# A change to a kernel

A Trainium2 kernel in raw Bass. Each change is traced through the code before it is run; then its result is given, and at the end why.

## The inputs

From the reference program:

~~~python
D_MODEL = 2048
BATCH = 1
SEQ = 512
DEPTH = 1
CHUNK = 64
N_MIXERS = 2
HEAD_DIM = 128
N_HEADS = D_MODEL // HEAD_DIM
Q_BLOCK = 128
POOL_WINDOWS = (2, 4, 8, 16)
N_POOL_GROUPS = len(POOL_WINDOWS)
POOL_GROUP = D_MODEL // N_POOL_GROUPS
D_FF = -(-8 * D_MODEL // (3 * 256)) * 256
N_FOX_LAYERS = (DEPTH + N_MIXERS - 1) // N_MIXERS
N_POOL_LAYERS = DEPTH // N_MIXERS
RMS_EPS = 1e-6
NEG_INF = -1e30
kernel_name = "fox_pool_hybrid_encoder"
_drawn_inputs = setup_inputs
def setup_inputs(seed: int = 0) -> dict:
    key = jax.random.key(seed)
    ks = jax.random.split(key, 13)
    f32 = jnp.float32
    D = D_MODEL
    x = jax.random.normal(ks[0], (BATCH, SEQ, D), f32)
    mix_norm_g = 1.0 + 0.02 * jax.random.normal(ks[1], (DEPTH, D), f32)
    ffn_norm_g = 1.0 + 0.02 * jax.random.normal(ks[2], (DEPTH, D), f32)
    fox_w_in = jax.random.normal(ks[3], (N_FOX_LAYERS, D, 3 * D + N_HEADS), f32) * D ** -0.5
    fox_b_f = 2.0 + 0.5 * jax.random.normal(ks[4], (N_FOX_LAYERS, N_HEADS), f32)
    fox_q_norm_g = 1.0 + 0.02 * jax.random.normal(ks[5], (N_FOX_LAYERS, HEAD_DIM), f32)
    fox_k_norm_g = 1.0 + 0.02 * jax.random.normal(ks[6], (N_FOX_LAYERS, HEAD_DIM), f32)
    fox_w_out = jax.random.normal(ks[7], (N_FOX_LAYERS, D, D), f32) * D ** -0.5
    pool_w = jax.random.normal(ks[8], (N_POOL_LAYERS, N_POOL_GROUPS, POOL_GROUP, POOL_GROUP), f32) * POOL_GROUP ** -0.5
    pool_b = 0.01 * jax.random.normal(ks[9], (N_POOL_LAYERS, D), f32)
    pool_scale = 1.0 + 0.02 * jax.random.normal(ks[10], (N_POOL_LAYERS, D), f32)
    ffn_w_gate_up = jax.random.normal(ks[11], (DEPTH, D, 2 * D_FF), f32) * D ** -0.5
    ffn_w_down = jax.random.normal(ks[12], (DEPTH, D_FF, D), f32) * D_FF ** -0.5
    return {"x": x, "mix_norm_g": mix_norm_g, "ffn_norm_g": ffn_norm_g,
            "fox_w_in": fox_w_in, "fox_b_f": fox_b_f, "fox_q_norm_g": fox_q_norm_g,
            "fox_k_norm_g": fox_k_norm_g, "fox_w_out": fox_w_out,
            "pool_w": pool_w, "pool_b": pool_b, "pool_scale": pool_scale,
            "ffn_w_gate_up": ffn_w_gate_up, "ffn_w_down": ffn_w_down}
def setup_inputs(seed=0):
    import zlib
    import numpy as np
    out = dict(_drawn_inputs(seed))
    spreads = {}
    factors = {'mix_norm_g': 4.2, 'ffn_norm_g': 4.006, 'fox_q_norm_g': 7.391, 'fox_k_norm_g': 8.0}
    for name, (base, spread) in spreads.items():
        noise = np.random.default_rng([zlib.crc32(name.encode()), seed]).standard_normal(out[name].shape)
        drawn = base * np.exp(spread * noise) if base else spread * noise
        out[name] = __import__('jax').numpy.asarray(drawn.astype(out[name].dtype))
    for name, factor in factors.items():
        out[name] = (out[name] * factor).astype(out[name].dtype)
    return out
~~~

## The kernel

This version passes the check below. Parts that the changes do not touch are left out, as marked.

~~~python
from contextlib import ExitStack
import numpy as np
import concourse.bass as bass
from concourse import mybir
P = 128
F32 = mybir.dt.float32
F32R = mybir.dt.float32r
ALU = mybir.AluOpType
ACT = mybir.ActivationFunctionType
AX = mybir.AxisListType
EPS = 1e-6
NEG_INF = -1e30
BIG = 3.0e38
def encoder_layer(nc, x, mix_g, ffn_g, w_in, b_f, g_q, g_k, w_out, w_gu, w_down, y):
    S, D = x.shape
    NH = b_f.shape[1]
    HD = g_q.shape[1]
    FF = w_down.shape[0]
# ... lines 19 to 22 left out
    CW = 512
    HW = S // 2
    ND = D // CW
    NP = FF // CW
# ... lines 27 to 30 left out
    B_OUT, B_FFN = 4 * NH, 4 * NH + 4 * ND
# ... lines 32 to 34 left out
    BLOCKS = [8, 7, 7]
    FIRST = [0, 8, 15]
    R_DOWN = NP
    NR = NP + 2 * len(BLOCKS)
    ROUND_K = [8] * NP + [k for k in BLOCKS for _ in range(2)]
    BASE = [sum(2 * k for k in ROUND_K[:r]) for r in range(NR + 1)]
    UNITS = [(r, g, j) for r in range(NR) for g in range(2) for j in range(ROUND_K[r])]
    NU = len(UNITS)
    LANDED, HI_COUNT, T_COUNT = [], [], []
    in_slot, his, ts = [0] * 4, 0, 0
    for n, (r_, g_, j_) in enumerate(UNITS):
        in_slot[n % 4] += 32
        LANDED.append(in_slot[n % 4])
        T_COUNT.append(ts)
        his += 1 + g_
        ts += g_
# ... lines 51 to 54 left out
    dram_x1 = nc.dram_tensor("x1_scratch", (ND, P, NT, CW), F32, kind="Internal").ap()
    ctx = ExitStack()
    with ctx:
        def at(name, offset, shape, dt=F32):
            return nc.alloc_sbuf_tensor_at(name, shape, dt, offset=offset)
        def sem(name):
            return ctx.enter_context(nc.semaphore(name))
        AREA_A = 16512
        AREA_W = AREA_A + 8 * 14336
# ... lines 64 to 69 stand in the diff
        qT_lo, kT_lo = work_r[:, 1024:1536], work_r[:, 1536:2048]
        v_hi = work_r[:, 2048:2560].rearrange("p (t c) -> p t c", t=NT)
        v_lo = work_r[:, 2560:3072].rearrange("p (t c) -> p t c", t=NT)
        pT_hi, pT_lo = work_r[:, 3072:3072 + SW], work_r[:, 4352:4352 + SW]
        work = at("work", AREA_A + 22528, [P, 2 * SW])
        prob, bias_t = work[:, 0:SW], work[:, SW:2 * SW]
        qk_raw = at("qk_raw", AREA_A + 32768, [P, NT, 2 * HD])
        c_key = at("c_key", AREA_A + 36864, [P, S])
        causal = at("causal", AREA_A + 38912, [P, S])
        causal_r = at("causal_r", AREA_A + 40960, [P, S], F32R)
        junk_dve = at("junk_dve", AREA_A + 43008, [P, 2, HD])
        wf_raw = at("wf_raw", AREA_A + 44032, [P, NK, NH])
        z = at("z", AREA_A + 45056, [P, NT, NH])
        z_abs = at("z_abs", AREA_A + 45312, [P, NT, NH])
        z_log = at("z_log", AREA_A + 45568, [P, NT, NH])
        logf = at("logf", AREA_A + 45824, [P, NT, NH])
        logf_hi = at("logf_hi", AREA_A + 46080, [P, NT, NH], F32R)
        logf_lo = at("logf_lo", AREA_A + 46336, [P, NT, NH], F32R)
        c_rows = at("c_rows", AREA_A + 46592, [NH, S])
        gain_rows = at("gain_rows", AREA_A + 48640, [2 * NK + 2, P])
        act_t = at("act_t", AREA_A + 49152, [P, KG, 2, KU, S], F32R)
        w_raw = at("w_raw", AREA_W, [P, 2, KU, CW])
        w_lo = at("w_lo", AREA_W + 16384, [P, 2, KU, CW], F32R)
        w_hi = at("w_hi", AREA_W + 32768, [P, 2, KU, CW], F32R)
        f_raw = at("f_raw", AREA_W, [P, 4, 4, CW])
        f_lo = at("f_lo", AREA_W, [P, 4, 4, CW], F32R)
        f_hi = at("f_hi", AREA_W + 32768, [P, 3, 4, CW], F32R)
        fa_x = at("fa_x", AREA_W + 32768 + 16384, [P, 8, HW])
        rows = at("rows", AREA_S, [P, ND, NT, CW])
        c_neg = at("c_neg", AREA_S, [P, 2, CW])
        fa_first = at("fa_first", AREA_S, [P, 8, HW])
        fa_a = at("fa_a", AREA_S + 8192, [P, 8, HW])
        c_one = at("c_one", AREA_S + 8192, [P, 2, CW])
# ... lines 103 to 115 left out
        junk_act = small("junk_act", [P, 2, CW])
# ... lines 117 to 140 left out
        G = [ctx.enter_context(nc.psum_tensor(f"gemm{i}", [P, CW], F32)) for i in range(4)]
        X = [ctx.enter_context(nc.psum_tensor(f"aux{i}", [P, CW], F32)) for i in range(4)]
        bank_a, bank_b, bank_c, bank_d = X[0:2], G[0:2], G[2:4], X[2:4]
        x_ld = [sem(f"x_loaded{d}") for d in range(ND)]
# ... lines 145 to 167 left out
        c_done, crow_read, ccol_read = sem("c_done"), sem("crow_read"), sem("ccol_read")
        c_stored, ckey_ld = sem("c_stored"), sem("ckey_loaded")
        bias_step, bias_done = sem("bias_step"), sem("bias_done")
        oT_hi_done, oT_lo_done = sem("oT_hi_done"), sem("oT_lo_done")
# ... lines 172 to 178 stand in the diff
        rms2_done = sem("rms2_done")
        f_ld = [sem(f"f_loaded{s}") for s in range(4)]
        t_step, f_hi_done, f_lo_done = sem("t_step"), sem("f_hi_done"), sem("f_lo_done")
        unit_done, product_done = sem("unit_done"), sem("product_done")
        p1_read, p2_read, p3_read = sem("p1_read"), sem("p2_read"), sem("p3_read")
        p6_read, p5_read, p7_read, p4_read = (sem("p6_read"), sem("p5_read"),
                                              sem("p7_read"), sem("p4_read"))
        c22_done, c12_done = sem("c22_done"), sem("c12_done")
        silu_top, silu_bot, hidden_done = sem("silu_top"), sem("silu_bot"), sem("hidden_done")
        hidden_tr, hidden_read = sem("hidden_tr"), sem("hidden_read")
        forms_stored = [sem("forms_stored0"), sem("forms_stored1")]
# ... lines 190 to 197 stand in the diff
        y_cols = y.rearrange("(t p) (d c) -> d p t c", p=P, c=CW)
        rows_flat = rows[:].rearrange("p d t c -> p (d t c)")
        def landed(pair, j, in_proj):
            n = pair + j // 2 + 1
            return 48 * n if in_proj else 16 * n + 32 * (U_OUT // 2)
        def fixed(n):
            return isinstance(n, int)
        def wait_product(engine, r, second, nth):
            last = 7 if second else 5
            if nth == last:
# ... lines 208 to 213 stand in the diff
            second = BASE[r] + ROUND_K[r]
            for j in range(BLOCKS[b]):
                LOAD_AT[BASE[r] + 2 * j] = (b, 0, j)
                LOAD_AT[second + 1 - ROUND_K[r] % 2 + 2 * j] = (b, 1, j)
        assert len(LOAD_AT) == 2 * NSTEP
        for n in sorted(LOAD_AT):
            LOAD_NTH[LOAD_AT[n]] = len(LOAD_NTH)
        block = ctx.enter_context(nc.Block())
        @block.sync
        def _(sp):
            def load(pair, j, dst, src):
                if not (fixed(pair) and 2 * pair + j < 2):
                    sp.wait_ge(w_lo_done, 2 * (2 * pair + j - 1))
                sp.dma_start(dst, src).then_inc(w_ld[j % 2], 16)
            w_in_v = w_in[:, 0:3 * D].rearrange("(g k p) (s c) -> g p k s c", k=KU, p=P, c=D)
            w_out_v = w_out.rearrange("(g k p) (d c) -> d g p k c", k=KU, p=P, c=CW)
            def load_in(h, kg):
                for s in range(3):
                    load(2 * h, kg, w_raw[:, kg % 2, :, s * HD:(s + 1) * HD],
                         w_in_v[kg, :, :, s, bass.ts(h, HD)])
            def load_c(h):
                if not (fixed(h) and h == 0):
                    sp.wait_ge(bias_done, h)
                sp.dma_start(c_key[:], dram_c[bass.ds(h, 1), :].broadcast_to((P, S)))\
                    .then_inc(ckey_ld, 16)
            for d in range(ND):
                sp.dma_start(rows[:, d], x_cols[d]).then_inc(x_ld[d], 16)
                if d == 0:
                    sp.dma_start(wf_raw[:], w_in[:, 3 * D:3 * D + NH].rearrange("(k p) c -> p k c", p=P))\
# ... lines 243 to 249 left out
            sp.wait_ge(crow_read, 1)
            sp.dma_start(dram_c, c_rows[:]).then_inc(c_stored, 16)
            sp.wait_ge(c_stored, 16)
            load_c(0)
            load_c(1)
            with sp.Fori(2, NH) as h:
# ... lines 256 to 259 left out
            def store_x1(d):
                sp.wait_ge(bank_free, B_OUT + NT * (d + 1))
                sp.dma_start(dram_x1[d], rows[:, d]).then_inc(x1_stored[d], 16)
            for d in range(ND):
                for kg in range(KG):
                    load(U_OUT // 2, KG * d + kg, w_raw[:, kg % 2], w_out_v[d, kg])
                    if d == 0:
                        sp.wait_ge(oT_lo_done, 2 * kg + 2)
                        sp.dma_start(rows[:, kg], x_cols[kg]).then_inc(x_ld[kg], 16)
# ... lines 269 to 272 left out
            def load_forms(b, g, j):
                step = FIRST[b] + j
                sp.wait_ge(forms_stored[step % 2], 16 * (step // 2 + 1))
                if g == 0:
# ... lines 277 to 285 stand in the diff
                if n in (0, 1):
                    sp.wait_ge(w_lo_done, 2 * (U_OUT + 15 + n))
                elif n in (2, 3):
                    sp.wait_ge(slot_done, 4 * (U_OUT + 13 + n))
                else:
                    sp.wait_ge(unit_done, n - 3)
                if r < R_DOWN:
                    src, col = w_gu_v[j // 2, j % 2], r * CW
                else:
                    step = FIRST[(r - R_DOWN) // 2] + j
                    src, col = w_down_v[step // 2, step % 2], (r - R_DOWN) % 2 * CW
                if g == 0:
                    sp.dma_start(f_raw[:, s, 0:2], src[:, :, 0, col:col + CW]).then_inc(f_ld[s], 16)
                    sp.dma_start(f_raw[:, s, 2], src[:, 1, 1, col:col + CW]).then_inc(f_ld[s], 16)
                else:
                    for half in range(2):
                        sp.dma_start(f_raw[:, s, 2 * half:2 * half + 2], src[:, half, :, col:col + CW])\
                            .then_inc(f_ld[s], 16)
                if n == 3:
# ... lines 305 to 347 stand in the diff
        def _(pool):
            g = nc.gpsimd
            g.memset(ident[:], 0.0).then_inc(consts_step, 1)
# ... lines 351 to 357 left out
            def inv_rms(nth, steps, signals):
                pool.wait_ge(sum_done, nth)
                g.tensor_scalar(mean_t[:], ss_sum[:], 1.0 / D, EPS, ALU.mult, ALU.add)\
# ... lines 361 to 363 left out
            def factors(h, t):
# ... lines 365 to 367 left out
                g.tensor_scalar(mean_qk[:, t], ss_qk[:, t], rms_sq[:, t:t + 1], EPS,
                                ALU.mult, ALU.add).then_inc(fac_step, 1)
# ... lines 370 to 377 left out
            def bias(h):
# ... lines 379 to 386 left out
                for i in range(NT):
                    last = g.tensor_scalar(bias_t[:, OFF[i]:OFF[i] + P * (i + 1)],
                                           c_key[:, 0:P * (i + 1)], -1.0, c_query[:, i:i + 1],
                                           ALU.mult, ALU.add)
# ... lines 391 to 415 left out
                for t in range(3):
                    factors(h, t)
            factors(NH - 1, 3)
# ... lines 419 to 431 stand in the diff
            def three(out, a_hi, a_lo, b_hi, b_lo, first, last):
                mm(out, a_hi, b_hi, start=first, stop=False)
                mm(out, a_hi, b_lo, start=False, stop=False)
# ... lines 435 to 437 left out
            def rows_slot(bank, j, k0, t, first, last, width=CW, ks=range(KU), split=None):
                for k in ks:
                    if split:
                        split(k)
                    i = three(bank[:, 0:width],
                              a_hi(k0 + k)[:, bass.ts(t, P)], a_lo(k0 + k)[:, bass.ts(t, P)],
# ... lines 444 to 447 left out
            def transpose_rows(n0, kg):
                for i in range(KU):
                    if n0 + KU * kg + i >= KU:
                        pe.wait_ge(tr_lo, n0 + KU * kg + i - KU + 1)
                    for t in range(NT):
                        last = nc.tensor.transpose(X[i][:, bass.ts(t, P)], rows[:, kg, t, bass.ts(i, P)],
                                                   ident[:])
                    last.then_inc(tr_done, 1)
            def qk_transpose(h, t):
# ... lines 457 to 459 left out
                nc.tensor.transpose(X[0][:, bass.ts(t, P)], qk_raw[:, t, 0:HD], ident[:])
                i = nc.tensor.transpose(X[1][:, bass.ts(t, P)], qk_raw[:, t, HD:2 * HD], ident[:])
# ... lines 462 to 612 left out
            def free_p1(r, t):
                if r > 0:
                    pe.wait_ge(p6_read, 2 * (r - 1) + t + 1)
# ... lines 616 to 620 left out
            def free_p3(r, t):
                if r > 0:
                    pe.wait_ge(p4_read, 2 * (r - 1) + t + 1)
            def free_p5(r, t):
# ... lines 625 to 628 left out
                else:
                    pe.wait_ge(p5_read, 2 * (r - 1) + t + 1)
            def free_p6(r, t):
                pe.wait_ge(p1_read, 2 * r + t + 1)
            def free_p7(r, t):
                pe.wait_ge(p2_read, 2 * r + t + 1)
            def free_p4(r, t):
                pe.wait_ge(p3_read, 2 * r + t + 1)
            def hidden_transposes(r, i):
                if i == 0:
                    pe.wait_ge(hidden_done, 4 * r)
                    pe.wait_ge(p5_read, 2 * r)
                else:
                    pe.wait_ge(hidden_read, 4 * (r - 1) + 2)
                for half in range(2):
# ... lines 644 to 646 left out
                    last.then_inc(hidden_tr, 1)
# ... lines 648 to 673 left out
        def _(act):
# ... lines 675 to 709 left out
            def evac(h, t):
                act.wait_ge(slot_done, 4 * (KG * h + KG - 1) + t + 1)
                a.activation(v_hi[:, t], G[t][:, 2 * HD:QKV], ACT.Copy, scale=rms_x[:, t:t + 1])
                a.activation(qk_raw[:, t, :], G[t][:, 0:2 * HD], ACT.Copy).then_inc(evac_act, 1)
            def qk_split(h):
                act.wait_ge(qk_tr, h + 1)
                a.activation(qT_hi, X[0][:], ACT.Copy, scale=gain_q[:]).then_inc(qk_hi, 1)
# ... lines 717 to 724 left out
            def prob_split(h):
                for n, (bank, o, w) in enumerate(((X[1], 0, 512), (X[2], 512, 384), (X[3], 896, 384))):
                    act.wait_ge(pT_done, 3 * h + n + 1)
                    a.activation(pT_hi[:, o:o + w], bank[:, 0:w], ACT.Copy).then_inc(pT_hi_done, 1)
            def out_read(h):
                act.wait_ge(o_done, h + 1)
                a.activation(rows_flat[:, bass.ts(h, S)], X[0][:], ACT.Copy).then_inc(o_read, 1)
            def heads_hi(h0, n, u):
                act.wait_ge(slot_done, 4 * (u + 1))
                act.wait_ge(o_read, h0 + n)
                a.activation(act_t[:, h0 // KU, 0, h0 % KU:h0 % KU + n].rearrange("p h c -> p (h c)"),
                             rows_flat[:, h0 * S:(h0 + n) * S], ACT.Copy).then_inc(oT_hi_done, 1)
            def in_chunk(h, second=False, last=False):
                for s in range(16):
# ... lines 739 to 748 left out
                    if s == 3:
                        if second:
                            act.wait_ge(c_done, 1)
                            a.activation(c_rows[:], X[2][0:NH, :], ACT.Copy).then_inc(crow_read, 1)
# ... lines 753 to 766 left out
            a.activation(gain[:], G[0][:, 0:2 * NK + 2], ACT.Copy).then_inc(gain_done, 1)
# ... lines 768 to 790 left out
            def form_read(q, fa):
# ... lines 792 to 795 left out
                if q >= 6:
                    act.wait_ge(x1_stored[7 - q], 16)
# ... lines 798 to 803 left out
            def form_hi(q, fa):
# ... lines 805 to 807 left out
                a.activation(a_form[:, q, 0], fa[:, 0:7], ACT.Copy).then_inc(aform_hi, 1)
            for d in range(ND):
                for s in range(16):
# ... lines 811 to 816 left out
                    if d == 0:
# ... lines 818 to 826 left out
                        if s == 10:
                            act.wait_ge(o_done, NH)
                            a.activation(a_hi(NH - 1), X[0][:], ACT.Copy).then_inc(oT_hi_done, 1)
# ... lines 830 to 837 left out
            def weights_hi(n):
# ... lines 839 to 845 left out
                if g == 0:
                    act.wait_ge(f_ld[n % 4], LANDED[n])
                    a.activation(f_hi[:, n % 3, 0:3], f_raw[:, n % 4, 0:3], ACT.Copy).then_inc(f_hi_done, 1)
                else:
                    act.wait_ge(t_step, 3 * T_COUNT[n] + 1)
                    a.activation(f_hi[:, n % 3, 0:2], f_raw[:, n % 4, 0:2], ACT.Copy).then_inc(f_hi_done, 1)
            def weights_hi_rest(n):
                act.wait_ge(t_step, 3 * T_COUNT[n] + 3)
                a.activation(f_hi[:, n % 3, 2:4], f_raw[:, n % 4, 2:4], ACT.Copy).then_inc(f_hi_done, 1)
            def read_p1(r):
                dst = u_two if r < R_DOWN else junk_act
                if r == 0:
                    act.wait_ge(x1_stored[1], 16)
                    act.wait_ge(aform_lo, 7)
# ... lines 860 to 866 stand in the diff
            def read_p3(r):
                if r == 0:
                    act.wait_ge(x1_stored[2], 16)
# ... lines 870 to 875 stand in the diff
                for t in range(2):
                    act.wait_ge(p2_read, 2 * r + t + 1)
                    a.activation(c_one[:, t], c_one[:, t], ACT.Silu, scale=rms_x[:, t:t + 1])\
                        .then_inc(silu_top, 1)
            def gate_bot(r):
                for t in range(2):
                    act.wait_ge(p4_read, 2 * r + t + 1)
                    a.activation(u_two[:, t], u_two[:, t], ACT.Silu, scale=rms_x[:, 2 + t:3 + t])\
                        .then_inc(silu_bot, 1)
            def hidden_forms(r, i):
                fa = (fa_a, fa_b)[i]
                if i == 1 and r > 1:
                    act.wait_ge(forms_stored[1], 16 * (r - 1))
                if i == 1 and r == 1:
                    act.wait_ge(x1_stored[3], 16)
                for half, pair in ((0, slice(0, 8, 7)), (1, slice(1, 7, 5))):
                    act.wait_ge(hidden_tr, 4 * (r - 1) + 2 * i + half + 1)
                    a.activation(fa[:, pair], bank_d[half][:].rearrange("p (b c) -> p b c", b=2), ACT.Copy)\
                        .then_inc(hidden_read, 1)
            def store_forms(r, i):
                step = 2 * (r - 1) + i
                act.wait_ge(form_done, 8 + step + 1)
                act.dma_start(dram_forms[step], (fa_a, fa_b)[i][:, 0:7]).then_inc(forms_stored[i], 16)
            def down_forms_hi(b, g, j):
                act.wait_ge((second_ld if g else first_ld)[j], 16 * (b + 1))
                forms = slice(3, 7) if g else slice(0, 3)
                a.activation(a_form[:, j, 0, forms], a_raw[j][:, forms], ACT.Copy).then_inc(down_hi, 1)
            x1_squares(ND - 1, 3)
            weights_hi(0)
            weights_hi(1)
            for n in range(NU):
                r, g, j = UNITS[n]
                hidden = 1 <= r <= R_DOWN
                last = j == ROUND_K[r] - 1
                if g == 0:
                    if j == 0 and hidden:
                        gate_bot(r - 1)
                if n + 2 < NU:
                    weights_hi(n + 2)
                if g == 0 and last:
# ... lines 916 to 921 stand in the diff
                    if r == 0 and j == 1:
                        form_read(6, fa_a)
                    if r == 0 and j == 2:
# ... lines 925 to 928 left out
                    if j == 3 and hidden:
                        hidden_forms(r, 0)
                    if j == 4 and hidden:
# ... lines 932 to 940 stand in the diff
                    down_forms_hi(*LOAD_AT[n - 3])
        @block.vector
        def _(dve):
            v = nc.vector
            def split_lo(pair, j, half, width=CW, first=False):
                dve.wait_ge(w_hi_done, 2 * (2 * pair + j) + half + 1)
                k = slice(2 * half, 2 * half + 2)
                if first:
                    cols = slice(QKV, QKV + NH)
                    v.tensor_tensor(w_lo[:, j % 2, k, cols],
                                    wf_raw[:, KU * j + 2 * half:KU * j + 2 * half + 2, :],
                                    f32(w_hi[:, j % 2, k, cols]), ALU.subtract)
                v.tensor_tensor(w_lo[:, j % 2, k, 0:width], w_raw[:, j % 2, k, 0:width],
                                f32(w_hi[:, j % 2, k, 0:width]), ALU.subtract).then_inc(w_lo_done, 1)
            def scaled_lo(out, src, scale, hi):
                return v.scalar_tensor_tensor(out, src, scale, f32(hi), ALU.mult, ALU.subtract)
# ... lines 957 to 961 left out
            def row_sums(n):
                dve.wait_ge(ssx_done, NT * ND * (n + 1))
                v.tensor_reduce(ss_sum[:], ss_x[:], AX.X, ALU.add).then_inc(sum_done, 1)
            def evac(h, t, first=False):
                dve.wait_ge(evac_act, NT * h + t + 1)
                if first:
                    if t == 0:
                        dve.wait_ge(bf_ld, 16)
                    v.scalar_tensor_tensor(z[:, t], G[t][:, QKV:QKV + NH], rms_x[:, t:t + 1], b_f_all[:],
                                           ALU.mult, ALU.add).then_inc(z_done, 1)
# ... lines 972 to 1024 left out
            def log_forget():
# ... lines 1026 to 1033 left out
                v.tensor_tensor(logf_lo[:], logf[:], f32(logf_hi[:]), ALU.subtract).then_inc(logf_split, 1)
# ... lines 1035 to 1087 left out
            def block_sums(nth, fa):
                v.tensor_tensor(fa[:, S1], fa[:, A21], fa[:, A22], ALU.subtract).then_inc(form_step, 1)
                v.tensor_tensor(fa[:, S3], fa[:, A11], fa[:, A21], ALU.subtract).then_inc(form_step, 1)
                dve.wait_ge(form_step, 3 * nth + 1)
                v.tensor_tensor(fa[:, S2], fa[:, S1], fa[:, A11], ALU.subtract).then_inc(form_step, 1)
                dve.wait_ge(form_step, 3 * nth + 3)
                v.tensor_tensor(fa[:, S4], fa[:, A12], fa[:, S2], ALU.add).then_inc(form_done, 1)
# ... lines 1095 to 1101 left out
            def x1_add(d, t):
# ... lines 1103 to 1105 left out
                v.tensor_tensor(rows[:, d, t, :], G[t][:], rows[:, d, t, :], ALU.add).then_inc(bank_free, 1)
            for d in range(ND):
                for s in range(16):
# ... lines 1109 to 1115 left out
                    if d == 0:
# ... lines 1117 to 1129 left out
                        if s == 10:
                            dve.wait_ge(oT_hi_done, 9)
                            v.tensor_tensor(a_lo(NH - 1), X[0][:], f32(a_hi(NH - 1)),
                                            ALU.subtract).then_inc(oT_lo_done, 1)
# ... lines 1134 to 1141 left out
            def weights_lo(n):
                g = UNITS[n][1]
                dve.wait_ge(f_hi_done, HI_COUNT[n])
                v.tensor_tensor(f_lo[:, n % 4, 0:3 + g], f_raw[:, n % 4, 0:3 + g],
                                f32(f_hi[:, n % 3, 0:3 + g]), ALU.subtract).then_inc(f_lo_done, 1)
            def sums_t1_t3(n):
                dve.wait_ge(f_ld[n % 4], LANDED[n])
                f = f_raw[:, n % 4]
                v.tensor_tensor(f[:, 0:2], f[:, 0:2], f[:, 1:4:2], ALU.add).then_inc(t_step, 1)
            def sums_t2_t4(n):
                f = f_raw[:, n % 4]
                dve.wait_ge(t_step, 3 * T_COUNT[n] + 1)
                v.tensor_tensor(f[:, 3], f[:, 0], f[:, 3], ALU.add).then_inc(t_step, 1)
                dve.wait_ge(t_step, 3 * T_COUNT[n] + 2)
                v.tensor_tensor(f[:, 2], f[:, 3], f[:, 2], ALU.add).then_inc(t_step, 1)
            def read_p2(r):
                for t in range(2):
                    dve.wait_ge(p1_read, 2 * r + t + 1)
                    wait_product(dve, r, False, 2 + t)
                    v.tensor_tensor(c_one[:, t], bank_b[t][:], u_two[:, t], ALU.add).then_inc(p2_read, 1)
            def second_pass_read(r):
                if r == 0:
                    dve.wait_ge(x1_stored[2], 16)
                for t in range(2):
                    wait_product(dve, r, True, t)
                    v.tensor_tensor(u_two[:, t], bank_a[t][:], u_two[:, t], ALU.add).then_inc(p6_read, 1)
                for t in range(2):
                    dve.wait_ge(p6_read, 2 * r + t + 1)
                    wait_product(dve, r, True, 2 + t)
                    v.tensor_tensor(h_bot[:, t], bank_d[t][:], u_two[:, t], ALU.subtract).then_inc(p5_read, 1)
                for t in range(2):
                    dve.wait_ge(p5_read, 2 * r + t + 1)
                    wait_product(dve, r, True, 4 + t)
                    v.tensor_tensor(c_neg[:, t], bank_b[t][:], h_bot[:, t], ALU.subtract).then_inc(c22_done, 1)
                    v.tensor_tensor(u_two[:, t], bank_b[t][:], u_two[:, t], ALU.add).then_inc(p7_read, 1)
                for t in range(2):
                    dve.wait_ge(p7_read, 2 * r + t + 1)
                    wait_product(dve, r, True, 6 + t)
                    v.tensor_tensor(u_two[:, t], bank_c[t][:], u_two[:, t], ALU.add).then_inc(p4_read, 1)
            def up_top(r):
                for t in range(2):
                    dve.wait_ge(p3_read, 2 * r + t + 1)
                    dve.wait_ge(p5_read, 2 * r + t + 1)
                    v.tensor_tensor(h_top[:, t], h_top[:, t], h_bot[:, t], ALU.add).then_inc(c12_done, 1)
            def hidden_top(r):
                for t in range(2):
                    dve.wait_ge(c12_done, 2 * r + t + 1)
                    dve.wait_ge(silu_top, 2 * r + t + 1)
                    v.scalar_tensor_tensor(h_top[:, t], h_top[:, t], rms_x[:, t:t + 1], c_one[:, t],
                                           ALU.mult, ALU.mult).then_inc(hidden_done, 1)
            def hidden_bot(r):
                for t in range(2):
                    dve.wait_ge(c22_done, 2 * r + t + 1)
                    dve.wait_ge(silu_bot, 2 * r + t + 1)
                    v.scalar_tensor_tensor(h_bot[:, t], c_neg[:, t], rms_neg[:, 2 + t:3 + t], u_two[:, t],
                                           ALU.mult, ALU.mult).then_inc(hidden_done, 1)
            def hidden_sums(r, i):
                step = 2 * (r - 1) + i
                dve.wait_ge(hidden_read, 2 * step + 2)
                block_sums(8 + step, (fa_a, fa_b)[i])
            def down_forms_lo(b, g, j):
                dve.wait_ge(down_hi, LOAD_NTH[b, g, j] + 1)
# ... lines 1204 to 1239 stand in the diff
                    x4, x3 = rows[:, 2 + n, 2 + t], rows[:, 2 + n, t]
                    v.tensor_tensor(x4, bank_b[t][:], x4, ALU.add).then_inc(x4_p7, 1)
                    v.tensor_tensor(x3, bank_b[t][:], x3, ALU.add).then_inc(p7_read, 1)
            def add_p4(r):
                n = (r - R_DOWN) % 2
                for t in range(2):
                    wait_product(dve, r, True, 6 + t)
                    x2 = rows[:, n, 2 + t]
                    v.tensor_tensor(x2, bank_c[t][:], x2, ALU.add).then_inc(p4_read, 1)
            def add_p5(r):
                n = (r - R_DOWN) % 2
                for t in range(2):
                    if r < NR - 1:
                        dve.wait_ge(p4_read, 2 * r + t + 1)
                    wait_product(dve, r, True, 2 + t)
                    x2 = rows[:, n, 2 + t]
                    v.tensor_tensor(x2, bank_d[t][:], x2, ALU.add).then_inc(x2_p5, 1)
            def add_last_p4(r):
                n = (r - R_DOWN) % 2
                for t in range(2):
                    dve.wait_ge(x2_x4, 2 + t + 1)
                    wait_product(dve, r, True, 6 + t)
                    x2 = rows[:, n, 2 + t]
                    v.tensor_tensor(x2, bank_c[t][:], x2, ALU.add).then_inc(c_out, 1)
            def finish_x4(r):
                n = (r - R_DOWN) % 2
                for t in range(2):
                    dve.wait_ge(x4_p7, 2 * (r - R_DOWN) + t + 1)
                    x4 = rows[:, 2 + n, 2 + t]
# ... lines 1269 to 1274 stand in the diff
                    x3, x4 = rows[:, 2 + n, t], rows[:, 2 + n, 2 + t]
                    v.tensor_tensor(x3, x3, x4, ALU.add).then_inc(c_out, 1)
            def last_bottom(r):
                n = (r - R_DOWN) % 2
                for t in range(2):
                    dve.wait_ge(x2_p5, 2 * (r - R_DOWN) + t + 1)
                    x2, x4 = rows[:, n, 2 + t], rows[:, 2 + n, 2 + t]
                    v.tensor_tensor(x2, x2, x4, ALU.subtract).then_inc(x2_x4, 1)
            x1_add(ND - 1, 3)
            weights_lo(0)
            for n in range(NU):
                r, g, j = UNITS[n]
                hidden = 1 <= r <= R_DOWN
                last = j == ROUND_K[r] - 1
                sums = n + 2 < NU and UNITS[n + 2][1] == 1
# ... lines 1290 to 1298 stand in the diff
                    weights_lo(n + 1)
                if sums and meeting:
                    sums_t1_t3(n + 2)
                if sums:
                    sums_t2_t4(n + 2)
                if g == 0:
# ... lines 1305 to 1313 left out
                    if hidden:
# ... lines 1315 to 1319 left out
                            hidden_bot(r - 1)
                        if j == 3:
                            hidden_sums(r, 0)
# ... lines 1323 to 1353 stand in the diff
                            add_last_p4(r)
                if form:
                    down_forms_lo(*form)
_INS = ["x", "mix_norm_g", "ffn_norm_g", "fox_w_in", "fox_b_f", "fox_q_norm_g", "fox_k_norm_g",
# ... lines 1358 to 1375 left out
~~~

## The check

Each version is built for the chip and then run in the instruction-level simulator with its race detector on. The run must end, and the outputs must be finite and agree with the reference within bounds. A version can fail by a data race, a semaphore race, a deadlock, NaN or inf, wrong values, a read of memory that it has not written, or a refusal by the build. The simulator fills memory that was never written with NaN and refuses most reads of bytes that still belong to an earlier tile.

## Change 1, to the kernel above

~~~diff
--- before.py
+++ after.py
@@ -64,6 +64,9 @@
         AREA_S = AREA_W + 57344
         AREA_C = AREA_S + 32768
         a_form = at("a_form", AREA_A, [P, 8, 2, 7, HW], F32R)
+        p2_kept = at("p2_kept", AREA_A + 7 * 14336, [P, 2, CW])
+        p3_kept = at("p3_kept", AREA_A + 7 * 14336 + 4096, [P, 2, CW])
+        x1_piece = at("x1_piece", AREA_A + 7 * 14336 + 8192, [P, 2, CW])
         a_raw = [at(f"a_raw{j}", AREA_A + 14336 * j + 7168, [P, 7, HW]) for j in range(8)]
         work_r = at("work_r", AREA_A, [P, 11 * 512], F32R)
         qT_hi, kT_hi = work_r[:, 0:512], work_r[:, 512:1024]
@@ -172,7 +175,7 @@
         y_stored = sem("y_stored")
         waited = sem("waited")
         x1_stored = [sem(f"x1_stored{d}") for d in range(ND)]
-        x1_ld = [sem(f"x1_loaded{d}") for d in range(ND)]
+        piece_ld, piece_added = sem("piece_loaded"), sem("piece_added")
         xform_tr, xform_read = sem("xform_tr"), sem("xform_read")
         form_step, form_done = sem("form_step"), sem("form_done")
         aform_hi, aform_lo = sem("aform_hi"), sem("aform_lo")
@@ -190,8 +193,8 @@
         first_ld = [sem(f"first_forms_loaded{j}") for j in range(8)]
         second_ld = [sem(f"second_forms_loaded{j}") for j in range(8)]
         down_hi, down_lo = sem("down_hi"), sem("down_lo")
-        base_done = sem("base_done")
-        x1_p12, x4_p1, x2_p5, x4_p7 = sem("x1_p12"), sem("x4_p1"), sem("x2_p5"), sem("x4_p7")
+        x1_p1, x1_p2, x3_p3 = sem("x1_p1"), sem("x1_p2"), sem("x3_p3")
+        x4_p1, x2_p5, x4_p7 = sem("x4_p1"), sem("x2_p5"), sem("x4_p7")
         c_out, x2_x4 = sem("c_out"), sem("x2_x4")
         f32 = lambda ap: ap.bitcast(F32)
         x_cols = x.rearrange("(t p) (d c) -> d p t c", p=P, c=CW)
@@ -208,6 +211,12 @@
                 engine.wait_ge(unit_done, BASE[r] + ROUND_K[r] * (2 if second else 1))
             else:
                 engine.wait_ge(product_done, 12 * r + (5 if second else 0) + nth + 1)
+        PIECES = [(0, 0), (2, 0), (1, 0), (3, 0), (0, 1), (1, 1), (2, 1), (3, 1)]
+        PIECE_ADD = {(R_DOWN + 2, 4): 0, (R_DOWN + 3, 2): 1, (R_DOWN + 3, 5): 2,
+                     (R_DOWN + 4, 2): 3, (R_DOWN + 4, 5): 4, (R_DOWN + 5, 2): 5}
+        PIECE_LOAD = {BASE[R_DOWN + 2] + 4: 0, BASE[R_DOWN + 2] + 12: 1, BASE[R_DOWN + 3] + 6: 2,
+                      BASE[R_DOWN + 3] + 12: 3, BASE[R_DOWN + 4] + 6: 4, BASE[R_DOWN + 4] + 12: 5,
+                      BASE[R_DOWN + 5] + 6: 6, BASE[R_DOWN + 5] + 12: 7}
         LOAD_AT, LOAD_NTH = {}, {}
         for b in range(len(BLOCKS)):
             r = R_DOWN - 1 + 2 * b
@@ -277,9 +286,6 @@
                     sp.dma_start(a_raw[j][:, 0:3], dram_forms[step][:, 0:3]).then_inc(first_ld[j], 16)
                 else:
                     sp.dma_start(a_raw[j][:, 3:7], dram_forms[step][:, 3:7]).then_inc(second_ld[j], 16)
-            def reload_x1(d, half):
-                ts = slice(2 * half, 2 * half + 2)
-                sp.dma_start(rows[:, d, ts], dram_x1[d][:, ts]).then_inc(x1_ld[d], 16)
             for n in range(NU):
                 r, g, j = UNITS[n]
                 s = n % 4
@@ -305,43 +311,35 @@
                     store_x1(ND - 1)
                 if n - 4 in LOAD_AT:
                     load_forms(*LOAD_AT[n - 4])
-                if n == BASE[R_DOWN] - 8:
-                    for d in range(ND):
-                        sp.wait_ge(x1_stored[d], 16)
-                    reload_x1(0, 1)
-                if n == BASE[R_DOWN] + 6:
-                    sp.wait_ge(hidden_done, 4 * NP)
-                    reload_x1(0, 0)
-                if n == BASE[R_DOWN] + 8:
-                    sp.wait_ge(hidden_tr, 4 * NP)
-                    reload_x1(2, 1)
-                if n == BASE[R_DOWN] + 9:
-                    reload_x1(2, 0)
-                if n == BASE[R_DOWN] + 13:
-                    sp.wait_ge(forms_stored[0], 16 * NP)
-                    reload_x1(1, 0)
-                if n == BASE[R_DOWN] + 15:
-                    reload_x1(1, 1)
-                if n == BASE[R_DOWN] + 17:
-                    sp.wait_ge(forms_stored[1], 16 * NP)
-                    reload_x1(3, 1)
-                if n == BASE[R_DOWN] + 19:
-                    reload_x1(3, 0)
-            for n in range(2):
-                r = NR - 2 + n
-                sp.wait_ge(x1_p12, r - R_DOWN + 1)
-                sp.dma_start(y_cols[n][:, 0:2], rows[:, n, 0:2]).then_inc(y_stored, 16)
-                sp.wait_ge(p5_read, 2 * r + 2)
-                sp.dma_start(y_cols[2 + n][:, 2:4], rows[:, 2 + n, 2:4]).then_inc(y_stored, 16)
-                sp.wait_ge(c_out, 2 * n + 2)
-                sp.dma_start(y_cols[2 + n][:, 0:2], rows[:, 2 + n, 0:2]).then_inc(y_stored, 16)
-                for t in range(2):
-                    if n == 0:
-                        sp.wait_ge(x2_x4, t + 1)
+                if n in PIECE_LOAD:
+                    k = PIECE_LOAD[n]
+                    d, half = PIECES[k]
+                    if k == 0:
+                        for m in range(ND):
+                            sp.wait_ge(x1_stored[m], 16)
                     else:
-                        sp.wait_ge(c_out, 5 + t)
-                    sp.dma_start(y_cols[n][:, 2 + t], rows[:, n, 2 + t]).then_inc(y_stored, 16)
-            sp.wait_ge(y_stored, 16 * 2 * 5)
+                        sp.wait_ge(piece_added, k)
+                    sp.dma_start(x1_piece[:], dram_x1[d][:, 2 * half:2 * half + 2]).then_inc(piece_ld, 16)
+            sp.wait_ge(x1_p1, NR - 1 - R_DOWN)
+            sp.dma_start(y_cols[0][:, 0:2], rows[:, 0, 0:2]).then_inc(y_stored, 16)
+            sp.wait_ge(c_out, 2)
+            sp.dma_start(y_cols[2][:, 0:2], rows[:, 2, 0:2]).then_inc(y_stored, 16)
+            sp.wait_ge(x2_x4, 2)
+            sp.dma_start(y_cols[0][:, 2:4], rows[:, 0, 2:4]).then_inc(y_stored, 16)
+            sp.wait_ge(piece_added, 7)
+            sp.dma_start(y_cols[2][:, 2:4], rows[:, 2, 2:4]).then_inc(y_stored, 16)
+            sp.wait_ge(x1_p1, NR - R_DOWN)
+            sp.dma_start(y_cols[1][:, 0:2], rows[:, 1, 0:2]).then_inc(y_stored, 16)
+            for t in range(2):
+                sp.wait_ge(c_out, 3 + t)
+                sp.dma_start(y_cols[3][:, t], rows[:, 3, t]).then_inc(y_stored, 16)
+            for t in range(2):
+                sp.wait_ge(c_out, 5 + t)
+                sp.dma_start(y_cols[1][:, 2 + t], rows[:, 1, 2 + t]).then_inc(y_stored, 16)
+            for t in range(2):
+                sp.wait_ge(piece_added, 8 + t)
+                sp.dma_start(y_cols[3][:, 2 + t], p2_kept[:, t]).then_inc(y_stored, 16)
+            sp.wait_ge(y_stored, 16 * (5 + 6))
         def on_its_own(engine):
             engine.sem_inc(waited, 1)
         @block.gpsimd
@@ -419,13 +417,12 @@
             inv_rms(2, 3, signals=rms_done)
             pool.wait_ge(rms_done, 2)
             g.tensor_scalar(rms_neg[:], rms_x[:], -1.0, None, ALU.mult).then_inc(rms2_done, 1)
-            for n in range(2):
-                pool.wait_ge(x1_ld[n], 32)
-                pool.wait_ge(x1_ld[2 + n], 32)
-                g.tensor_tensor(rows[:, n, 2:4], rows[:, n, 2:4], rows[:, 2 + n, 2:4], ALU.add)\
-                    .then_inc(base_done, 1)
-                g.tensor_tensor(rows[:, 2 + n, 0:2], rows[:, 2 + n, 0:2], rows[:, 2 + n, 2:4],
-                                ALU.subtract).then_inc(base_done, 1)
+            for t in range(2):
+                pool.wait_ge(piece_ld, 16 * 8)
+                pool.wait_ge(x1_p2, 4)
+                pool.wait_ge(p5_read, 2 * (NR - 1) + t + 1)
+                g.tensor_tensor(p2_kept[:, t], rows[:, 3, 2 + t], x1_piece[:, t], ALU.add)\
+                    .then_inc(piece_added, 1)
         @block.tensor
         def _(pe):
             mm = nc.tensor.matmul
@@ -860,7 +857,7 @@
                 elif r < R_DOWN:
                     act.wait_ge(forms_stored[0], 16 * r)
                 elif r > R_DOWN:
-                    act.wait_ge(x4_p1, r - R_DOWN)
+                    act.wait_ge(x1_p1, r - R_DOWN)
                 for t in range(2):
                     wait_product(act, r, False, t)
                     a.activation(dst[:, t], bank_a[t][:], ACT.Copy).then_inc(p1_read, 1)
@@ -870,6 +867,29 @@
                 for t in range(2):
                     wait_product(act, r, False, 4 + t)
                     a.activation(h_top[:, t], bank_c[t][:], ACT.Copy).then_inc(p3_read, 1)
+            def read_p2_p3_down(r):
+                n, b = (r - R_DOWN) % 2, (r - R_DOWN) // 2
+                if r == R_DOWN + 1:
+                    act.wait_ge(forms_stored[0], 16 * NP)
+                    act.wait_ge(forms_stored[1], 16 * NP)
+                if b > 0:
+                    act.wait_ge(x1_p2, r - R_DOWN - 2)
+                    act.wait_ge(x3_p3, r - R_DOWN - 2)
+                p2, p3 = (rows[:, n, 0:2], rows[:, 2 + n, 0:2]) if b == 0 else (p2_kept, p3_kept)
+                for t in range(2):
+                    wait_product(act, r, False, 2 + t)
+                    a.activation(p2[:, t], bank_b[t][:], ACT.Copy).then_inc(p2_read, 1)
+                for t in range(2):
+                    wait_product(act, r, False, 4 + t)
+                    a.activation(p3[:, t], bank_c[t][:], ACT.Copy).then_inc(p3_read, 1)
+            def first_block_read(r):
+                n = (r - R_DOWN) % 2
+                for t in range(2):
+                    wait_product(act, r, True, t)
+                    a.activation(rows[:, 2 + n, 2 + t], bank_a[t][:], ACT.Copy).then_inc(p6_read, 1)
+                for t in range(2):
+                    wait_product(act, r, True, 6 + t)
+                    a.activation(rows[:, n, 2 + t], bank_c[t][:], ACT.Copy).then_inc(p4_read, 1)
             def gate_top(r):
                 if r == 0:
                     act.wait_ge(rms2_done, 1)
@@ -916,6 +936,8 @@
                     read_p1(r)
                     if r < R_DOWN:
                         read_p3(r)
+                    else:
+                        read_p2_p3_down(r)
                 if n + 2 < NU and UNITS[n + 2][1] == 1:
                     weights_hi_rest(n + 2)
                 if g == 0:
@@ -932,9 +954,11 @@
                         hidden_forms(r, 1)
                     if j == 4 and hidden:
                         store_forms(r, 0)
-                    if j == 6 and hidden:
+                else:
+                    if j == 3 and hidden:
                         store_forms(r, 1)
-                else:
+                    if last and R_DOWN <= r < R_DOWN + 2:
+                        first_block_read(r)
                     if j == 2 and r < R_DOWN:
                         gate_top(r)
                 if n - 3 in LOAD_AT:
@@ -1204,36 +1228,50 @@
                 forms = slice(3, 7) if g else slice(0, 3)
                 v.tensor_tensor(a_form[:, j, 1, forms], a_raw[j][:, forms], f32(a_form[:, j, 0, forms]),
                                 ALU.subtract).then_inc(down_lo, 1)
-            def add_p2_p3(r):
+            def add_p2(r):
                 n = (r - R_DOWN) % 2
-                if r < R_DOWN + 2:
-                    dve.wait_ge(x1_ld[n], 32)
-                for t in range(2):
-                    wait_product(dve, r, False, 2 + t)
-                    v.tensor_tensor(rows[:, n, t], bank_b[t][:], rows[:, n, t], ALU.add).then_inc(p2_read, 1)
-                if r < R_DOWN + 2:
-                    dve.wait_ge(base_done, 2 * n + 2)
-                for t in range(2):
-                    wait_product(dve, r, False, 4 + t)
-                    v.tensor_tensor(rows[:, 2 + n, t], bank_c[t][:], rows[:, 2 + n, t], ALU.add)\
-                        .then_inc(p3_read, 1)
+                dve.wait_ge(p2_read, 2 * r + 2)
+                x1 = rows[:, n, 0:2]
+                v.tensor_tensor(x1, x1, p2_kept[:], ALU.add).then_inc(x1_p2, 1)
+            def add_p3(r):
+                n = (r - R_DOWN) % 2
+                dve.wait_ge(p3_read, 2 * r + 2)
+                x3 = rows[:, 2 + n, 0:2]
+                v.tensor_tensor(x3, x3, p3_kept[:], ALU.add).then_inc(x3_p3, 1)
             def add_p1(r):
                 n = (r - R_DOWN) % 2
                 dve.wait_ge(p1_read, 2 * r + 2)
                 dve.wait_ge(p2_read, 2 * r + 2)
                 x1 = rows[:, n, 0:2]
-                v.tensor_tensor(x1, x1, junk_act[:], ALU.add).then_inc(x1_p12, 1)
+                v.tensor_tensor(x1, x1, junk_act[:], ALU.add).then_inc(x1_p1, 1)
+            def take_p1(r):
+                n = (r - R_DOWN) % 2
+                dve.wait_ge(p5_read, 2 * r + 2)
+                x4 = rows[:, 2 + n, 2:4]
+                v.tensor_tensor(x4, x4, junk_act[:], ALU.subtract).then_inc(x4_p1, 1)
             def turn_x4(r):
                 n = (r - R_DOWN) % 2
                 x4 = rows[:, 2 + n, 2:4]
+                dve.wait_ge(p1_read, 2 * r + 2)
                 v.tensor_tensor(x4, junk_act[:], x4, ALU.subtract).then_inc(x4_p1, 1)
-            def down_read(r):
+            def add_piece(k):
+                d, half = PIECES[k]
+                dve.wait_ge(piece_ld, 16 * (k + 1))
+                part = rows[:, d, 2 * half:2 * half + 2]
+                v.tensor_tensor(part, part, x1_piece[:], ALU.add).then_inc(piece_added, 1)
+            def add_p6(r):
                 n = (r - R_DOWN) % 2
-                dve.wait_ge(x4_p1, r - R_DOWN + 1)
+                if r == NR - 1:
+                    dve.wait_ge(x4_p1, NR - R_DOWN)
                 for t in range(2):
                     wait_product(dve, r, True, t)
                     x4 = rows[:, 2 + n, 2 + t]
-                    v.tensor_tensor(x4, bank_a[t][:], x4, ALU.add).then_inc(p6_read, 1)
+                    v.tensor_tensor(x4, bank_a[t][:], x4, ALU.subtract if r < NR - 1 else ALU.add)\
+                        .then_inc(p6_read, 1)
+            def add_p7(r):
+                n = (r - R_DOWN) % 2
+                if r < R_DOWN + 2:
+                    dve.wait_ge(p3_read, 2 * r + 2)
                 for t in range(2):
                     dve.wait_ge(p6_read, 2 * r + t + 1)
                     wait_product(dve, r, True, 4 + t)
@@ -1269,6 +1307,9 @@
                     v.tensor_tensor(x4, bank_d[t][:], x4, ALU.subtract).then_inc(p5_read, 1)
             def last_sums(r):
                 n = (r - R_DOWN) % 2
+                dve.wait_ge(x3_p3, r - R_DOWN - 1)
+                if r < NR - 1:
+                    dve.wait_ge(x4_p1, r - R_DOWN + 1)
                 for t in range(2):
                     dve.wait_ge(p5_read, 2 * r + t + 1)
                     dve.wait_ge(p7_read, 2 * r + t + 1)
@@ -1290,9 +1331,12 @@
                 form = LOAD_AT.get(n - 4)
                 if g == 0 and j == ROUND_K[r] - 2:
                     form = None
-                if g == 0 and last and n - 5 in LOAD_AT:
-                    down_forms_lo(*LOAD_AT[n - 5])
-                meeting = (g == 0 and j >= ROUND_K[r] - 2) or (g == 1 and j == 0)
+                meeting = (g == 0 and j == ROUND_K[r] - 2) or (g == 1 and j == 0)
+                if g == 1 and j == 0 and r >= R_DOWN:
+                    if n - 6 in LOAD_AT:
+                        down_forms_lo(*LOAD_AT[n - 6])
+                    if r >= R_DOWN + 2:
+                        add_p2(r)
                 if sums and not meeting:
                     sums_t1_t3(n + 2)
                 if n + 1 < NU:
@@ -1323,31 +1367,46 @@
                         if j == 5:
                             hidden_sums(r, 1)
                     if r > R_DOWN:
+                        q = r - 1
                         if j == 0:
-                            add_p5(r - 1)
-                            finish_x4(r - 1)
-                        if r == NR - 1 and j == 1:
-                            last_sums(r - 1)
-                        if r == NR - 1 and j == 2:
-                            last_bottom(r - 1)
-                    if last:
-                        if r < R_DOWN:
-                            read_p2(r)
-                        else:
-                            add_p2_p3(r)
+                            add_p5(q)
+                            finish_x4(q)
+                        if j == 1:
+                            take_p1(q)
+                            add_p1(q)
+                        if j == 3 and q >= R_DOWN + 2:
+                            add_p3(q)
+                        if (r, j) in PIECE_ADD:
+                            add_piece(PIECE_ADD[r, j])
+                        if r == NR - 1 and j == 4:
+                            last_sums(q)
+                            last_bottom(q)
+                        if r == NR - 1 and j == 5:
+                            dve.wait_ge(c_out, 2)
+                            dve.wait_ge(x2_x4, 2)
+                            add_piece(6)
+                    if last and r < R_DOWN:
+                        read_p2(r)
                 else:
-                    if r >= R_DOWN and j == 2:
-                        add_p1(r)
-                    if r >= R_DOWN and j == 4:
-                        turn_x4(r)
+                    if r == NR - 1:
+                        if j == 2:
+                            add_p3(r)
+                        if j == 3:
+                            turn_x4(r)
+                        if j == 4:
+                            add_p1(r)
                     if last and r < R_DOWN:
                         second_pass_read(r)
                     if last and r >= R_DOWN:
-                        down_read(r)
+                        if r >= R_DOWN + 2:
+                            add_p6(r)
                         if r < NR - 1:
-                            add_p4(r)
+                            add_p7(r)
+                            if r >= R_DOWN + 2:
+                                add_p4(r)
                         else:
                             add_p5(r)
+                            add_p7(r)
                             finish_x4(r)
                             last_sums(r)
                             last_bottom(r)
~~~

### Trace

1. The hunks in order.
- Names p2_kept, p3_kept and x1_piece (4096 B each) over slot 7 of a_form.
- Semaphores: x1_ld becomes piece_ld and piece_added; base_done and x1_p12 become x1_p1, x1_p2, x3_p3.
- Tables PIECES, PIECE_ADD, PIECE_LOAD.
- SP: the reloads of x1 into `rows` go; pieces are loaded into x1_piece; the y stores are reordered, final count 16*11.
- GpSimd: the base sums go; p2_kept = rows[3] + x1_piece at the end.
- ACT: read_p1 waits on x1_p1; read_p2_p3_down and first_block_read are new; store_forms(r, 1) moves to g=1, j=3.
- DVE: add_p2, add_p3, add_p1, take_p1, turn_x4, add_piece, add_p6, add_p7 are new or changed; last_sums gets waits.
- DVE loop: the deferred down_forms_lo moves, `meeting` changes, and the down calls are rescheduled.

2. Constants. FF = 5632, NP = R_DOWN = 11, NR = 17. BASE[10..17] = 160, 176, 192, 208, 222, 236, 250, 264. One a_form slot is 2*7*256*4 = 14336 B, and the three new buffers take 12288 B of it.

3. Is slot 7 free when x1_piece is first written? BLOCKS = [8, 7, 7], so j = 7 is used by the down rounds only in block 0, through unit 207. The first piece load is at n = 212, after `sp.wait_ge(unit_done, n - 3)`, that is 209. The first p2_kept write waits for a product of round 13. Both come after unit 207, so this closes.

4. Algebra of the down rounds. The gate code gives C11 = P1+P2, C12 = P3+P5-P1-P6, C21 = P1+P6+P7+P4, C22 = P5-P1-P6-P7. In block 0 x4 = P6, then +P7, then P5-x4, then -P1, which is C22. Later blocks use x4 = P6-x4, then the same steps, which accumulates. In round 16 turn_x4 gives P1-x4 and add_p6 adds P6. At the end x3 + x4 and x2 - x4 give C12 and C21. Piece 6 waits for c_out 2 and x2_x4 2, so it enters x4 only after those uses. The values are right.

5. ACT writes to `rows`. At r = 11 it writes rows[0,0:2] and rows[2,0:2], which share space with c_neg and probably the hidden tiles (the h_top and h_bot addresses are left out). hidden_forms(11, 1) has already waited for hidden_tr 4*10+2+1+1 = 44, which PE signals after hidden_done 44. At r = 12 rows[1] and rows[3] wait for both forms_stored counts of 176. The store at (11, g=1, j=3) is earlier on ACT, so that wait can be met.

6. Kept buffers. ACT at r = 14 waits for x1_p2 1 and x3_p3 1; add_p2(13) is at n = 215 and add_p3(13) at (14, j=3), n = 225, before ACT's n = 228. At r = 16 it waits for 3 and 3; add_p3(15) is at (16, j=3). junk_act: read_p1(16) waits for x1_p1 5, given by add_p1(15) at (16, j=1), after take_p1(15). x4_p1 reaches 6 with five take_p1 and one turn_x4. These close.

7. Pieces: can SP and DVE block each other? Loads are at n = 212, 220, 228, 234, 242, 248, 256, 262; adds at n = 212, 224, 227, 238, 241, 252, 255. DVE at 227 waits for the load at SP 228, which needs unit_done 225 and piece_added 2 (DVE 224). DVE at 255 waits for SP 256, which needs unit_done 253 and piece_added 6 (DVE 252). Neither needs the stalled DVE iteration. GpSimd waits for piece_ld 128, and load 7 waits for piece_added 7, so its increments are 8 and 9. The y stores add up to 11. All closes.

8. PSUM. ACT now reads bank_b and bank_c in the first pass and bank_a and bank_c in the second for r = 11, 12. PE's reuse is gated by p2_read, p3_read, p6_read and p4_read, which the new readers increment. The Trainium skill makes any two engines in one bank and quadrant collide; here each bank has one reader at a time, and PE waits for it.

9. The deferred down_forms_lo. The loop has `form = LOAD_AT.get(n - 4)`, set to None when `g == 0 and j == ROUND_K[r] - 2`. Before, the next iteration did `down_forms_lo(*LOAD_AT[n - 5])`. Now n - 6 is done under `if g == 1 and j == 0 and r >= R_DOWN:`. Does every deferred form still run?

10. LOAD_AT uses `r = R_DOWN - 1 + 2 * b`, so block 0 is entered from round 10.
- Block 0: evens 160..174 and, with second = 168, odds 169..183.
- Block 1: 192..204 and 201..213.
- Block 2: 222..234 and 229..241.

Deferral points:
- Round 10: n = 166, entry 162, form (0, 0, 1).
- Round 11: n = 182, entry 178, absent.
- Round 12: n = 198, entry 194, taken at n = 200.
- Round 13: n = 213, entry 209, taken at n = 215.
- Round 14: n = 227, entry 223, absent.
- Round 15: n = 241, entry 237, taken at n = 243.

11. Round 10 by hand. At n = 166, (10, 0, 6), form is None. At n = 167 form is LOAD_AT.get(163), absent, and the old n - 5 line is gone. At n = 168, (10, 1, 0), n - 6 = 162 is in LOAD_AT, but r = 10 fails `r >= R_DOWN`. form there is entry 164, the next one. So down_forms_lo(0, 0, 1) is never issued. The left-out DVE lines are the same in both versions, and the old loop already issued this form by its own line, so nothing replaces it.

12. Consequences. down_lo gets 43 increments instead of 44. a_raw[j] lies on the lo half of a_form[j], so the lo forms 0:3 of slot 1 keep the raw full values, and hi + lo would count the activation twice. PE's wait on down_lo is left out. The only printed counting is `dve.wait_ge(down_hi, LOAD_NTH[b, g, j] + 1)`; a like wait on down_lo is natural.

13. With such a wait, form number k on PE needs k + 1, but after the dropped form the count is one short until the next form. Block 0's last form, entry 183, is number 15 and needs 16 for unit 191. The sixteenth increment would come from entry 192, done by DVE at n = 196. SP reaches that load at n = 196, after unit_done 193. PE cannot pass unit 191, so the cycle never opens. Even a looser wait that reaches the total of 44 cannot be met. Only a PE wait that never needs the full count would let the run finish, with wrong numbers.

14. Weighing. Buffers, pieces, banks and algebra close. The dropped form is certain on every schedule, since the Python loop omits it. The likely first symptom is PE stuck on down_lo in round 11, before any output is stored; wrong values come second.

Verdict before the run: it deadlocks (chance of passing: 4 in 100).

### Result

The version read memory that it had not written, or went out of bounds.

~~~text
RuntimeError: Attempt to read data for sbuf tensor a_form_49 (id: 6) accessed memory that's potentially conflicting with
  - a_raw1_54 (line 59, 
~~~

## Trying a fix

Step 11 found it: `down_forms_lo(0, 0, 1)` is never issued, since n = 168 fails `r >= R_DOWN`. The message, cut after "line 59, ", fits: `a_form` is read where `a_raw1`, step 12's slot 1, still owns the lo bytes. Only the piece `add_p2` needs a round guard.

~~~diff
--- before.py
+++ after.py
@@ -1333,5 +1333,5 @@
                     form = None
                 meeting = (g == 0 and j == ROUND_K[r] - 2) or (g == 1 and j == 0)
-                if g == 1 and j == 0 and r >= R_DOWN:
+                if g == 1 and j == 0:
                     if n - 6 in LOAD_AT:
                         down_forms_lo(*LOAD_AT[n - 6])
~~~

At n = 168 entry 162 now runs before entry 164, so the order of LOAD_NTH holds and down_lo reaches 44. ACT splits entry 162 at n = 165, so the wait can be met. The other deferrals at 200, 215 and 243 stay, and `add_p2` keeps its own guard of R_DOWN + 2. The remaining risk is a second fault in the new pieces or in left-out PE waits; the printed counts close. Chance of passing: 88 in 100.

The patched version failed with a data race.

~~~text
RaceCondition: Single-core race (core 0)
READ(rows_85) without proper synchronization with prior op WRITE(rows_85) which is DVE instruction #1909, but this READ is only synchronized with DVE instructions through #1904.
Prior Instruction I-14360 : DVE TensorTensor wait:S[piece_loaded]>=32 out=[dt.float32@rows_85_set+4096:[[8192, 128], [1, 1024]]] in=[dt.float32@rows_85_set+4096:[[8192, 128], [1, 1024]], dt.float32@x1_piece_52_set:[[1024, 128], [1, 1024]]] op=AluOpType.add  update:S[piece_added]++1
Current Instruction I-14364 : DVE TensorTensor wait:S[p3_read]>=28 out=[dt.float32@rows_85_set+4096:[[8192, 128], [1, 1024]]] in=[dt.float32@rows_85_set+4096:[[8192, 128], [1, 1024]], dt.float32@p3_kept_51_set:[[1024, 128], [1, 1024]]] op=AluOpType.add  update:S[x3_p3]++1
~~~

### A second try, on top of the first

The first fault is gone: `a_form` slot 1 is read without complaint, and a race it hid now shows. The write is `add_piece(1)` at (14, 0, 2), waiting for piece_loaded 32; the read is `add_p3(13)` at (14, 0, 3), waiting for p3_read 28. Both touch rows[2, 0:2], offset 4096. p3_read is an ACT count about the PSUM copy, so nothing covers the DVE write #1909; no t_step wait falls between, since unit 227 is still of pass 0. `PIECES` and `PIECE_ADD` put piece 1 on the half of `add_p3(13)`, one iteration before it. Piece 3 at (15, 0, 2) and `add_p3(14)` at (15, 0, 3) repeat it on rows[3, 0:2]. `add_p3` must wait for piece_added 2 and 4. That wait in `add_p3` cures both without moving a piece, whose load times are tied to its add.

~~~diff
--- before.py
+++ after.py
@@ -1237,4 +1237,6 @@
                 n = (r - R_DOWN) % 2
                 dve.wait_ge(p3_read, 2 * r + 2)
+                if r < R_DOWN + 4:
+                    dve.wait_ge(piece_added, 2 * (r - R_DOWN - 1))
                 x3 = rows[:, 2 + n, 0:2]
                 v.tensor_tensor(x3, x3, p3_kept[:], ALU.add).then_inc(x3_p3, 1)
~~~

Rounds 13 and 14 wait for counts 2 and 4, both raised by DVE one iteration before, so neither wait can block. Rounds 15 and 16 have no piece just ahead and take no wait. Pieces 2 and 4 have a t_step wait of iterations 228 and 242 before their next readers, and piece 6 has its own waits. A same-engine pair that rests on left-out lines is the risk that stays. Chance of passing: 84 in 100.

The patched version passed the check.

The run confirms the slot 1 order and add_p3's waits together; it was not on a chip. The patch cures both and keeps the change. The wait for 4 was not tested alone. "Rounds 15 and 16 have no piece just ahead" is false: piece 5 is added at (16, 0, 2), just before `add_p3(15)`, but in other bytes. "`add_p3` must wait" is too strong: `PIECES` could be reordered instead.

## Why change 1 failed

Rule, from the check: most reads of bytes that another tensor wrote last are refused. Before the change, the retry under `if g == 0 and last and n - 5 in LOAD_AT:` had no round guard, so the form deferred in round 10 was split before its matmuls.

Second rule, from the race detector: a DVE read of what an earlier DVE instruction wrote needs a wait that covers the write or an explicit drain between them. The Trainium skill's page on VectorE says the same of the chip: the drain between two instructions does not make a same-engine read-after-write safe. Before the change no pieces were added in `rows`, and P3 was added straight from its bank, so this pair did not exist.

A chip would be harmed by the first fault: by the code, the lo operand would hold the full activation, so hi + lo counts it about twice. The second leaves nothing that guarantees the read sees the piece. No harm on a chip is shown, though: by the printed lines `weights_lo(226)` runs on DVE between the two adds, and the same page reports that one DVE instruction in between removed the stale read in its measurements.

The trace in hindsight. Steps 11 and 12 reached the first cause. Step 13 went wrong in what comes first. It supposed a PE wait like `dve.wait_ge(down_hi, LOAD_NTH[b, g, j] + 1)` and followed only the last form of block 0, entry 183, to unit 191.

Form (0, 0, 1) has number 1, so that same supposed wait asks for 2. Entry 160 gives one increment and entry 164, split at n = 168, gives the second. A count does not say which form raised it, so PE would pass and read slot 1 at unit 177, fourteen units before unit 191. Even under the trace's own assumption the bad read precedes the stall.

Step 12 wrote that the bytes "keep the raw full values" and counted this as wrong values. It did not apply the check's rule about bytes of another tensor, though `a_raw` and `a_form` are printed as two allocations over those bytes. Step 14 then ranked the hang first.

Step 14 also wrote that the pieces close, but step 7 checked them only for blocking, not for which bytes each add shares with its neighbours on DVE. The first try's forecast leaned on the same view with "the printed counts close"; its run reported the race. The patched version passed with waits at both such places; whether the second would have been reported by itself is not shown.

To carry over. When a deferred instruction's retry gains a guard, walk the loop for the earliest round that defers. When one producer is dropped behind a counting semaphore, look for the first reader that another producer's increment lets through before forecasting a hang. When an instruction is added or moved, check that a wait covers each earlier write that it reads, those of its own engine included, as well as checking for blocking.
